# Splitting the shared key/value projection into two stages, with V projected before K, on all engines

A Trainium2 kernel in raw Bass, reviewed for correctness before it was run.

## The reference

~~~python
import math
import jax
import jax.numpy as jnp
from jax import lax
import numpy as np
D_MODEL = 1024
BATCH = 1
SEQ = 512
DEPTH = 2
DEC_BATCH = 1
DEC_SEQ = 64
PAST_LEN = 1024
CHUNK = 64
N_A = DEPTH // 2
N_B = DEPTH - N_A
GROUP = 16
N_GROUPS = D_MODEL // GROUP
P_STATE = 64
HEAD_DIM = 64
V_DIM = 2 * HEAD_DIM
N_HEADS = D_MODEL // V_DIM
D_FF = ((8 * D_MODEL // 3 + 127) // 128) * 128
ROPE_THETA = 10000.0
Q_BLOCK = 128
ALPHA = (2 * DEPTH) ** 0.25
BETA = (8 * DEPTH) ** -0.25
LN_EPS = 1e-5
RMS_EPS = 1e-5
kernel_name = 'yoco_s5_diffattn_streaming_step'
def layer_norm(x, g, b):
    xf = x.astype(jnp.float32)
    mu = jnp.mean(xf, axis=-1, keepdims=True)
    var = jnp.mean(jnp.square(xf - mu), axis=-1, keepdims=True)
    return ((xf - mu) * lax.rsqrt(var + LN_EPS) * g + b).astype(x.dtype)
def swiglu(x, w_in, w_out):
    a, gate = jnp.split(x @ w_in, 2, axis=-1)
    return (jax.nn.silu(a) * gate) @ w_out
def rope(x, pos):
    half = HEAD_DIM // 2
    inv = ROPE_THETA ** (-jnp.arange(half, dtype=jnp.float32) / half)
    ang = pos.astype(jnp.float32)[:, None] * inv[None, :]
    cos = jnp.cos(ang)[:, None, :]
    sin = jnp.sin(ang)[:, None, :]
    xf = x.astype(jnp.float32)
    x1, x2 = xf[..., :half], xf[..., half:]
    return jnp.concatenate([x1 * cos - x2 * sin, x1 * sin + x2 * cos], axis=-1).astype(x.dtype)
def s5_discretise(a_re, a_im, log_dt, b_re, b_im):
    f32 = jnp.float32
    lam_re = jnp.minimum(a_re.astype(f32), -1e-4)
    lam_im = a_im.astype(f32)
    dt = jnp.exp(log_dt.astype(f32))[:, None]
    mag = jnp.exp(lam_re * dt)
    lb_re = mag * jnp.cos(lam_im * dt)
    lb_im = mag * jnp.sin(lam_im * dt)
    den = lam_re * lam_re + lam_im * lam_im
    n_re = lb_re - 1.0
    c_re = (n_re * lam_re + lb_im * lam_im) / den
    c_im = (lb_im * lam_re - n_re * lam_im) / den
    b_re = b_re.astype(f32)
    b_im = b_im.astype(f32)
    bb_re = c_re[..., None] * b_re - c_im[..., None] * b_im
    bb_im = c_re[..., None] * b_im + c_im[..., None] * b_re
    return lb_re, lb_im, bb_re, bb_im
def complex_affine_combine(e1, e2):
    a1r, a1i, b1r, b1i = e1
    a2r, a2i, b2r, b2i = e2
    return (a2r * a1r - a2i * a1i,
            a2r * a1i + a2i * a1r,
            a2r * b1r - a2i * b1i + b2r,
            a2r * b1i + a2i * b1r + b2i)
def s5_mixer(x, h0_re, h0_im, a_re, a_im, log_dt, b_re, b_im, c_re, c_im, d_skip, w_glu):
    B, L, _ = x.shape
    f32 = jnp.float32
    lb_re, lb_im, bb_re, bb_im = s5_discretise(a_re, a_im, log_dt, b_re, b_im)
    c_re = c_re.astype(f32)
    c_im = c_im.astype(f32)
    blk = min(CHUNK, L)
    n_blk = L // blk
    u = x.astype(f32)
    u_blocks = u.reshape(B, n_blk, blk, N_GROUPS, GROUP).transpose(1, 0, 2, 3, 4)
    def block_step(carry, u_blk):
        h_re, h_im = carry
        bu_re = jnp.einsum('gpc,btgc->btgp', bb_re, u_blk)
        bu_im = jnp.einsum('gpc,btgc->btgp', bb_im, u_blk)
        bu_re = bu_re.at[:, 0].add(lb_re * h_re - lb_im * h_im)
        bu_im = bu_im.at[:, 0].add(lb_re * h_im + lb_im * h_re)
        a_r = jnp.broadcast_to(lb_re, bu_re.shape)
        a_i = jnp.broadcast_to(lb_im, bu_im.shape)
        _, _, hs_re, hs_im = lax.associative_scan(complex_affine_combine, (a_r, a_i, bu_re, bu_im), axis=1)
        y_blk = jnp.einsum('gcp,btgp->btgc', c_re, hs_re) - jnp.einsum('gcp,btgp->btgc', c_im, hs_im)
        return (hs_re[:, -1], hs_im[:, -1]), y_blk
    (h_re, h_im), y = lax.scan(block_step, (h0_re.astype(f32), h0_im.astype(f32)), u_blocks)
    y = y.transpose(1, 0, 2, 3, 4).reshape(B, L, D_MODEL) + d_skip.astype(f32) * u
    z = jax.nn.gelu(y).astype(x.dtype)
    out, gate = jnp.split(z @ w_glu, 2, axis=-1)
    return out * jax.nn.sigmoid(gate), h_re, h_im
def shared_kv(h, pos, w_kv):
    B, L, _ = h.shape
    k, v = jnp.split(h @ w_kv, 2, axis=-1)
    k = rope(k.reshape(B, L, 2 * N_HEADS, HEAD_DIM), pos).reshape(B, L, N_HEADS, 2, HEAD_DIM)
    return k, v.reshape(B, L, N_HEADS, V_DIM)
def diff_attend(q, q_pos, segments, lam):
    scale = HEAD_DIM ** -0.5
    scores = []
    for k, _, k_pos in segments:
        s = jnp.einsum('bqhmd,bkhmd->bhmqk', q, k).astype(jnp.float32) * scale
        visible = (k_pos[None, :] // CHUNK) <= (q_pos[:, None] // CHUNK)
        scores.append(jnp.where(visible, s, -1e30))
    p = jax.nn.softmax(jnp.concatenate(scores, axis=-1), axis=-1)
    p = p[:, :, 0] - lam * p[:, :, 1]
    out = 0.0
    start = 0
    for k, v, _ in segments:
        n = k.shape[1]
        out = out + jnp.einsum('bhqk,bkhe->bqhe', p[..., start:start + n].astype(v.dtype), v)
        start += n
    return out
def diff_attention(x, pos, k_sh, v_sh, k_past, v_past, pos_past, w_q, lam_vec, subln_g, w_o, layer_idx):
    B, L, _ = x.shape
    q = rope((x @ w_q).reshape(B, L, 2 * N_HEADS, HEAD_DIM), pos).reshape(B, L, N_HEADS, 2, HEAD_DIM)
    lam_init = 0.8 - 0.6 * math.exp(-0.3 * layer_idx)
    lv = lam_vec.astype(jnp.float32)
    lam = jnp.exp(jnp.sum(lv[0] * lv[1])) - jnp.exp(jnp.sum(lv[2] * lv[3])) + lam_init
    segments = [(k_sh, v_sh, pos)]
    if k_past is not None:
        segments = [(k_past, v_past, pos_past)] + segments
    if L <= Q_BLOCK:
        o = diff_attend(q, pos, segments, lam)
    else:
        n_qb = L // Q_BLOCK
        q_blocks = q.reshape(B, n_qb, Q_BLOCK, N_HEADS, 2, HEAD_DIM).transpose(1, 0, 2, 3, 4, 5)
        pos_blocks = pos.reshape(n_qb, Q_BLOCK)
        o = lax.map(lambda qp: diff_attend(qp[0], qp[1], segments, lam), (q_blocks, pos_blocks))
        o = o.transpose(1, 0, 2, 3, 4).reshape(B, L, N_HEADS, V_DIM)
    of = o.astype(jnp.float32)
    of = of * lax.rsqrt(jnp.mean(of * of, axis=-1, keepdims=True) + RMS_EPS) * subln_g * (1.0 - lam_init)
    return of.astype(x.dtype).reshape(B, L, D_MODEL) @ w_o
def run_trunk(x, pos, h0_re, h0_im, k_past, v_past, pos_past, w):
    new_re, new_im = [], []
    k_sh = v_sh = None
    for l in range(DEPTH):
        if l == N_A:
            k_sh, v_sh = shared_kv(x, pos, w['attn_w_kv'])
        g, b = w['ln_g'][l], w['ln_b'][l]
        x = layer_norm(ALPHA * x + 0.5 * swiglu(x, w['ffn_w_in'][l, 0], w['ffn_w_out'][l, 0]), g[0], b[0])
        if l < N_A:
            y, hr, hi = s5_mixer(x, h0_re[l], h0_im[l], w['ssm_a_re'][l], w['ssm_a_im'][l], w['ssm_log_dt'][l],
                                 w['ssm_b_re'][l], w['ssm_b_im'][l], w['ssm_c_re'][l], w['ssm_c_im'][l],
                                 w['ssm_d'][l], w['ssm_w_glu'][l])
            new_re.append(hr)
            new_im.append(hi)
        else:
            j = l - N_A
            y = diff_attention(x, pos, k_sh, v_sh, k_past, v_past, pos_past, w['attn_w_q'][j], w['attn_lam'][j],
                               w['attn_subln_g'][j], w['attn_w_o'][j], l)
        x = layer_norm(ALPHA * x + y, g[1], b[1])
        x = layer_norm(ALPHA * x + 0.5 * swiglu(x, w['ffn_w_in'][l, 1], w['ffn_w_out'][l, 1]), g[2], b[2])
    return x, jnp.stack(new_re), jnp.stack(new_im), k_sh, v_sh
def setup_inputs(seed: int = 0) -> dict:
    key = jax.random.key(seed)
    ks = jax.random.split(key, 24)
    f32 = jnp.float32
    def nrm(k, shape, s):
        return jax.random.normal(k, shape, f32) * s
    D = D_MODEL
    x_prompt = nrm(ks[0], (BATCH, SEQ, D), 1.0)
    x_sample = nrm(ks[1], (DEC_BATCH, DEC_SEQ, D), 1.0)
    cache_k = nrm(ks[2], (DEC_BATCH, PAST_LEN, N_HEADS, 2, HEAD_DIM), 1.0)
    cache_v = nrm(ks[3], (DEC_BATCH, PAST_LEN, N_HEADS, V_DIM), 1.0)
    state_ssm_re = nrm(ks[4], (N_A, DEC_BATCH, N_GROUPS, P_STATE), 0.1)
    state_ssm_im = nrm(ks[5], (N_A, DEC_BATCH, N_GROUPS, P_STATE), 0.1)
    ln_g = 1.0 + nrm(ks[6], (DEPTH, 3, D), 0.01)
    ln_b = nrm(ks[7], (DEPTH, 3, D), 0.01)
    ffn_w_in = nrm(ks[8], (DEPTH, 2, D, 2 * D_FF), D ** -0.5)
    ffn_w_out = nrm(ks[9], (DEPTH, 2, D_FF, D), (D_FF ** -0.5) * BETA)
    ssm_a_re = -0.5 + nrm(ks[10], (N_A, N_GROUPS, P_STATE), 0.01)
    ssm_a_im = math.pi * jnp.arange(P_STATE, dtype=f32) + nrm(ks[11], (N_A, N_GROUPS, P_STATE), 0.01)
    ssm_log_dt = jax.random.uniform(ks[12], (N_A, N_GROUPS), f32, math.log(1e-3), math.log(1e-1))
    ssm_b_re = nrm(ks[13], (N_A, N_GROUPS, P_STATE, GROUP), (2 * GROUP) ** -0.5)
    ssm_b_im = nrm(ks[14], (N_A, N_GROUPS, P_STATE, GROUP), (2 * GROUP) ** -0.5)
    ssm_c_re = nrm(ks[15], (N_A, N_GROUPS, GROUP, P_STATE), P_STATE ** -0.5)
    ssm_c_im = nrm(ks[16], (N_A, N_GROUPS, GROUP, P_STATE), P_STATE ** -0.5)
    ssm_d = nrm(ks[17], (N_A, D), 1.0)
    glu_scale = jnp.concatenate([jnp.full((D,), BETA, f32), jnp.ones((D,), f32)])
    ssm_w_glu = nrm(ks[18], (N_A, D, 2 * D), D ** -0.5) * glu_scale
    attn_w_q = nrm(ks[19], (N_B, D, D), D ** -0.5)
    kv_scale = jnp.concatenate([jnp.ones((D,), f32), jnp.full((D,), BETA, f32)])
    attn_w_kv = nrm(ks[20], (D, 2 * D), D ** -0.5) * kv_scale
    attn_lam = nrm(ks[21], (N_B, 4, HEAD_DIM), 0.1)
    attn_subln_g = 1.0 + nrm(ks[22], (N_B, V_DIM), 0.01)
    attn_w_o = nrm(ks[23], (N_B, D, D), (D ** -0.5) * BETA)
    return {'x_prompt': x_prompt, 'x_sample': x_sample, 'cache_k': cache_k, 'cache_v': cache_v,
            'state_ssm_re': state_ssm_re, 'state_ssm_im': state_ssm_im,
            'ln_g': ln_g, 'ln_b': ln_b, 'ffn_w_in': ffn_w_in, 'ffn_w_out': ffn_w_out,
            'ssm_a_re': ssm_a_re, 'ssm_a_im': ssm_a_im, 'ssm_log_dt': ssm_log_dt,
            'ssm_b_re': ssm_b_re, 'ssm_b_im': ssm_b_im, 'ssm_c_re': ssm_c_re, 'ssm_c_im': ssm_c_im,
            'ssm_d': ssm_d, 'ssm_w_glu': ssm_w_glu,
            'attn_w_q': attn_w_q, 'attn_w_kv': attn_w_kv, 'attn_lam': attn_lam,
            'attn_subln_g': attn_subln_g, 'attn_w_o': attn_w_o}
def reference(x_prompt, x_sample, cache_k, cache_v, state_ssm_re, state_ssm_im,
              ln_g, ln_b, ffn_w_in, ffn_w_out,
              ssm_a_re, ssm_a_im, ssm_log_dt, ssm_b_re, ssm_b_im, ssm_c_re, ssm_c_im, ssm_d, ssm_w_glu,
              attn_w_q, attn_w_kv, attn_lam, attn_subln_g, attn_w_o):
    w = {'ln_g': ln_g, 'ln_b': ln_b, 'ffn_w_in': ffn_w_in, 'ffn_w_out': ffn_w_out,
         'ssm_a_re': ssm_a_re, 'ssm_a_im': ssm_a_im, 'ssm_log_dt': ssm_log_dt,
         'ssm_b_re': ssm_b_re, 'ssm_b_im': ssm_b_im, 'ssm_c_re': ssm_c_re, 'ssm_c_im': ssm_c_im,
         'ssm_d': ssm_d, 'ssm_w_glu': ssm_w_glu,
         'attn_w_q': attn_w_q, 'attn_w_kv': attn_w_kv, 'attn_lam': attn_lam,
         'attn_subln_g': attn_subln_g, 'attn_w_o': attn_w_o}
    b_p, l_p, _ = x_prompt.shape
    pos_p = jnp.arange(l_p, dtype=jnp.int32)
    h0 = jnp.zeros((N_A, b_p, N_GROUPS, P_STATE), jnp.float32)
    y_prompt, p_ssm_re, p_ssm_im, p_k, p_v = run_trunk(x_prompt, pos_p, h0, h0, None, None, None, w)
    past = cache_k.shape[1]
    pos_past = jnp.arange(past, dtype=jnp.int32)
    pos_s = past + jnp.arange(x_sample.shape[1], dtype=jnp.int32)
    y_sample, s_ssm_re, s_ssm_im, s_k, s_v = run_trunk(x_sample, pos_s, state_ssm_re, state_ssm_im,
                                                       cache_k, cache_v, pos_past, w)
    return (y_prompt, y_sample, p_ssm_re, p_ssm_im, p_k, p_v, s_ssm_re, s_ssm_im, s_k, s_v)
_drawn_inputs = setup_inputs
def setup_inputs(seed=0):
    import zlib
    import numpy as np
    out = dict(_drawn_inputs(seed))
    spreads = {}
    factors = {'ssm_a_re': 3.982, 'ssm_c_re': 5.007, 'ssm_c_im': 5.048, 'attn_subln_g': 8.0}
    for name, (base, spread) in spreads.items():
        noise = np.random.default_rng([zlib.crc32(name.encode()), seed]).standard_normal(out[name].shape)
        drawn = base * np.exp(spread * noise) if base else spread * noise
        out[name] = jnp.asarray(drawn.astype(out[name].dtype))
    for name, factor in factors.items():
        out[name] = (out[name] * factor).astype(out[name].dtype)
    return out
~~~

## The kernel before

This version passed the check below.

Parts that the change does not touch are left out, as marked.

~~~python
import math
from contextlib import ExitStack
import numpy as np
import concourse.bass as bass
from concourse import mybir
F32 = mybir.dt.float32
F32R = mybir.dt.float32r
I32 = mybir.dt.int32
ALU = mybir.AluOpType
ACT = mybir.ActivationFunctionType
AX = mybir.AxisListType
P = 128
D = 1024
DT = D // P
SEQ, DEC, PAST = 512, 64, 1024
T = SEQ + DEC
DEPTH = 2
FF = ((8 * D // 3 + 127) // 128) * 128
FT = FF // P
CHUNK = 64
HD, NH = 64, 8
GROUPS, GC, PS = 64, 16, 64
NPAIR = GROUPS // 2
ALPHA = (2 * DEPTH) ** 0.25
LN_EPS = RMS_EPS = 1e-5
SCALE = HD ** -0.5
TT = [(i * P, min(P, T - i * P)) for i in range(5)]
CS = (slice(0, 2 * P), slice(2 * P, T))
NT = (2 * P, T - 2 * P)
NMAX = max(NT)
TILES_OF = ((0, 1), (2, 3, 4))
BLK = 4
GB = 16
NGRP = (NT[0] // (BLK * GB), NT[1] // (BLK * GB))
NBLK = (NT[0] // BLK, NT[1] // BLK)
LEVELS = 4
PARTS = (8, 7, 7)
KMAX = 8
RAWS, WS, PSS = 4, 3, 4
FIRST, ROWS = {}, []
def _stage(key, count, k):
    FIRST[key] = len(ROWS)
    ROWS.extend([k] * count)
def _ffn(f, h, parts=(0, 1, 2), held=False):
    for p in parts:
        _stage(("in", f, h, p), 2 * PARTS[p], DT)
        if not (held and p == parts[-1]):
            _stage(("out", f, h, p), DT, PARTS[p])
_ffn(0, 0)
_ffn(0, 1, held=True)
_stage(("glu", 0), 2 * DT, DT)
_stage(("out", 0, 1, 2), DT, PARTS[2])
_ffn(1, 0)
_stage(("glu", 1), 2 * DT, DT)
_stage(("kv", 0), 2 * DT, DT)
_ffn(1, 1)
_ffn(2, 0)
_stage(("kv", 1), 2 * DT, DT)
_ffn(2, 1)
for _h in range(2):
    _stage(("q", _h), DT, DT)
for _h in range(2):
    _stage(("o", _h), DT, DT)
for _h in range(2):
    _ffn(3, _h)
N_TILES = len(ROWS)
HID = {}
for _f in range(4):
    for _h in range(2):
        for _p in range(len(PARTS)):
            HID[_f, _h, _p] = (2 * _f + _h) * FT + sum(PARTS[:_p])
X_IN, X_GELU, X_LN1, X_LN2, X_LN3, X_ATT, X_LN4 = (8 * i for i in range(7))
X_OF_FFN = (X_IN, X_LN1, X_LN2, X_LN4)
LN_TURN = {(0, 0): 0, (1, 0): 1, (0, 1): 2, (2, 0): 3, (1, 1): 4, (2, 1): 5}
for _l in range(3, 6):
    for _h in range(2):
        LN_TURN[_l, _h] = 2 * _l + _h
LN_OF_FFN = (0, 2, 3, 5)
TWO_PI_1 = 6.28125
TWO_PI_2 = float(np.float32(2 * math.pi - TWO_PI_1))
TWO_PI_3 = float(2 * math.pi - TWO_PI_1 - TWO_PI_2)
LN2_1 = 0.693359375
LN2_2 = math.log(2) - LN2_1
ROUND = 1.5 * 2.0 ** 23
LAM_INIT = 0.8 - 0.6 * math.exp(-0.3 * 1)
def wait(eng, sem, value):
    if value > 0:
        eng.wait_ge(sem, value)
def chained(*works):
# ... lines 90 to 119 left out
def build(nc, x_prompt, x_sample, cache_k, cache_v, state_re, state_im, ln_g, ln_b, w_in, w_out,
# ... lines 121 to 124 left out
    with ctx:
        def sem(name):
            return ctx.enter_context(nc.semaphore(name))
        start = (nc.sbuf_base + 31) // 32 * 32
        room = nc.sbuf_usable_end - start - 64
        ctx.enter_context(nc.sbuf_tensor("slab", [P, room], mybir.dt.uint8))
# ... lines 131 to 146 left out
        raw = [keep(f"raw{s}", [P, KMAX, P]) for s in range(RAWS)]
        wh = [keep(f"wh{s}", [P, KMAX, P], F32R) for s in range(WS)]
        wl = [keep(f"wl{s}", [P, KMAX, P], F32R) for s in range(WS)]
        ones = keep("ones", [P, P])
        maskrow = keep("maskrow", [1, P + CHUNK])
# ... lines 152 to 213 left out
        kt_at = km.at
        kT = km("kT", [P, NH, T])
        vt_at = km.at
        vtok = km("vtok", [P, 5, D])
# ... lines 218 to 252 left out
        ps = ctx.enter_context(nc.psum_tensor("tile_ps", [P, PSS, 512], F32))
        misc = ctx.enter_context(nc.psum_tensor("misc", [P, 4, 512], F32))
        mflat = misc[:].rearrange("p b n -> p (b n)")
        scr_w = nc.dram_tensor("scr_w", [DT, P, 2 * 4 * P], F32).ap()
        scr_c = nc.dram_tensor("scr_c", [DT, P, 2 * 4 * BLK * 32], F32).ap()
        scr_t = nc.dram_tensor("scr_t", [DT, P, 4 * BLK * 32], F32).ap()
# ... lines 259 to 261 left out
        tile_done = sem("tile_done")
        drained = [sem(f"drained{s}") for s in range(PSS)]
        hh_ready = sem("hh_ready")
        hl_ready = sem("hl_ready")
# ... lines 266 to 291 left out
        glu_v = w_glu.rearrange("a (k p) c -> (a p) k c", p=P)
        kv_v = w_kv.rearrange("(k p) c -> p k c", p=P)
        q_v = w_q.rearrange("a (k p) c -> (a p) k c", p=P)
        o_v = w_o.rearrange("a (k p) c -> (a p) k c", p=P)
# ... lines 296 to 303 left out
        def sp_in(sp, f, h, p):
            n, f0 = FIRST["in", f, h, p], sum(PARTS[:p])
            for i in range(PARTS[p]):
                sp_tile(sp, n + 2 * i, w_in_v[f // 2, f % 2], (f0 + i) * P)
                sp_tile(sp, n + 2 * i + 1, w_in_v[f // 2, f % 2], (FT + f0 + i) * P)
        def sp_out(sp, f, h, p):
            n, f0 = FIRST["out", f, h, p], sum(PARTS[:p])
            for d in range(DT):
                sp_tile(sp, n + d, w_out_v[f // 2, f % 2][:, f0:f0 + PARTS[p]], d * P)
        def sp_ffn(sp, f, h, held=False):
            for p in range(len(PARTS)):
                sp_in(sp, f, h, p)
                if not (held and p == len(PARTS) - 1):
                    sp_out(sp, f, h, p)
        def sp_plain(sp, key, view, count, after=None):
            for i in range(count):
                sp_tile(sp, FIRST[key] + i, view, i * P)
                if after is not None and i == 6:
                    after(sp)
        def sp_glu(sp, h):
            for i in range(DT):
                n = FIRST["glu", h] + 2 * i
                sp_tile(sp, n, glu_v, i * P + D)
                sp_tile(sp, n + 1, glu_v, i * P)
        def act_hi(act, n):
            if n < N_TILES:
                k = ROWS[n]
                act.wait_ge(w_loaded[n % RAWS], 16 * (n // RAWS) + 16)
                wait(act, tile_done, n - WS + 1)
                nc.scalar.copy(wh[n % WS][:, 0:k, :], raw[n % RAWS][:, 0:k, :]).then_inc(w_hi, 1)
        def dve_lo(dve, n):
            if n < N_TILES:
                k = ROWS[n]
                dve.wait_ge(w_hi, n + 1)
                nc.vector.tensor_tensor(wl[n % WS][:, 0:k, :], raw[n % RAWS][:, 0:k, :],
                                        wh[n % WS][:, 0:k, :].bitcast(F32), ALU.subtract).then_inc(w_lo, 1)
        def act_drained(act, n):
            if n:
                act.wait_ge(drained[(n - 1) % PSS], (n - 1) // PSS + 1)
        def pe_tile(pe, n, h, hi, lo, ready=None, have=0):
            pe.wait_ge(w_lo, n + 1)
            wait(pe, drained[n % PSS], n // PSS)
            o, w = ps[:, n % PSS, 0:NT[h]], n % WS
            for kk in range(ROWS[n]):
                if ready is not None:
# ... lines 349 to 354 left out
        def bank(n, h):
            return ps[:, n % PSS, 0:NT[h]]
        def pe_plain(pe, key, h, count, have, beside=None):
            for i in range(count):
                pe_tile(pe, FIRST[key] + i, h, xh[h], xl[h], None if i else x_ready[h], have)
                step(beside)
        def pe_in(pe, f, h, p, beside=None):
            for i in range(2 * PARTS[p]):
                pe_tile(pe, FIRST["in", f, h, p] + i, h, xh[h], xl[h], None if i or p else x_ready[h], X_OF_FFN[f])
                step(beside)
        def pe_out(pe, f, h, p, beside=None):
            for d in range(DT):
                pe_tile(pe, FIRST["out", f, h, p] + d, h, hh, hl, None if d else hl_ready, HID[f, h, p])
                step(beside)
        def act_in(act, f, h, p, beside=None):
            N = NT[h]
            for i in range(PARTS[p]):
                n = FIRST["in", f, h, p] + 2 * i
                act.wait_ge(tile_done, n + 1)
                act_drained(act, n)
                nc.scalar.activation(sil[:, 0:N], bank(n, h), ACT.Silu).then_inc(drained[n % PSS], 1)
                act_hi(act, n + WS)
                step(beside)
                act_hi(act, n + 1 + WS)
                act.wait_ge(drained[(n + 1) % PSS], (n + 1) // PSS + 1)
                nc.scalar.copy(hh[:, i, 0:N], hf[:, 0:N]).then_inc(hh_ready, 1)
                step(beside)
        def act_out(act, f, h, p, beside=None):
            act_prepare(act, ("out", f, h, p), DT, beside)
        def act_prepare(act, key, count, beside):
            for i in range(count):
                act_hi(act, FIRST[key] + i + WS)
                step(beside)
        def dve_in(dve, f, h, p, beside=None):
            N = NT[h]
            for i in range(PARTS[p]):
                n = FIRST["in", f, h, p] + 2 * i
                dve_lo(dve, n + WS)
                step(beside)
                dve.wait_ge(tile_done, n + 2)
                dve.wait_ge(drained[n % PSS], n // PSS + 1)
                wait(dve, hl_ready, HID[f, h, p] + i)
                nc.vector.scalar_tensor_tensor(out=hf[:, 0:N], in0=sil[:, 0:N], scalar=0.5, in1=bank(n + 1, h),
                                               op0=ALU.mult, op1=ALU.mult).then_inc(drained[(n + 1) % PSS], 1)
                dve_lo(dve, n + 1 + WS)
                step(beside)
        def dve_out(dve, f, h, p, beside=None):
            dve_add(dve, ("out", f, h, p), h, 1.0 if p else ALPHA, beside)
        def dve_add(dve, key, h, alpha, beside=None):
            for d in range(DT):
                n = FIRST[key] + d
                dve.wait_ge(tile_done, n + 1)
                nc.vector.scalar_tensor_tensor(out=r[:, d, CS[h]], in0=r[:, d, CS[h]], scalar=alpha, in1=bank(n, h),
                                               op0=ALU.mult, op1=ALU.add).then_inc(drained[n % PSS], 1)
                dve_lo(dve, n + WS)
                step(beside)
        halves_issued, hl_issued, sums_issued, squares_issued, lows_issued = [0], [0], [0], [0], [0, 0]
# ... lines 412 to 420 left out
        def pool_in(pool, f, h, p, beside=None):
            N = NT[h]
# ... lines 423 to 430 left out
        def pool_out(pool, f, h, p, beside=None):
            for d in range(DT):
                if p == len(PARTS) - 1:
                    n = FIRST["out", f, h, p] + d
                    pool_sum(pool, LN_OF_FFN[f], h, d, drained[n % PSS], n // PSS + 1)
                step(beside)
        def pool_sum(pool, ln, h, d, ready, count):
# ... lines 438 to 448 left out
        LN_STEPS = 12
# ... lines 450 to 580 left out
        N_SMALL = 16 * 22
# ... lines 582 to 607 left out
        def dve_setup(dve):
            V = nc.vector
# ... lines 610 to 612 left out
            for d in range(0, DT, 2):
# ... lines 614 to 616 left out
                if d < 2:
                    dve_lo(dve, 0)
            dve_lo(dve, 1)
            dve_lo(dve, 2)
        def act_setup(act):
            act_hi(act, 0)
# ... lines 623 to 658 left out
        REST = 18
# ... lines 660 to 676 left out
        def dve_rest(dve):
            V = nc.vector
# ... lines 679 to 700 left out
        def v_exp(dve, out, x_, a, b, c, kint=kint[:, :]):
            V = nc.vector
# ... lines 703 to 717 left out
        def v_cmul(dve, orr, oi, ar, ai, br, bi, t0, t1, by=1):
            V = nc.vector
# ... lines 720 to 736 left out
        LAM, ANGLES, PARAMS = 5, 6, 19
        def dve_lam(dve):
            V = nc.vector
            X = [tmp[:, i, :] for i in range(20)]
# ... lines 741 to 750 left out
        def dve_params(dve):
            V = nc.vector
            X = [tmp[:, i, :] for i in range(20)]
# ... lines 754 to 808 left out
        def dve_powers(dve):
            V = nc.vector
# ... lines 811 to 833 left out
        def dve_tables(dve):
            V = nc.vector
# ... lines 836 to 856 left out
        def pool_tables(pool):
            G = nc.gpsimd
# ... lines 859 to 951 left out
        TABLES = 5 * DT + 5
# ... lines 953 to 968 left out
        SCAN = (10, 11)
        INPUTS = 4
# ... lines 971 to 983 left out
        Y_DVE = ((0, 0), (0, 1), (0, 2), (0, 3))
        Y_ACT = tuple((jj, q) for jj in (1, 2, 3) for q in range(4))
# ... lines 986 to 999 left out
        def dve_scan(dve, h, grp):
            V, G = nc.vector, NGRP[h]
            X = hs[:, grp].rearrange("p r q g i -> p (r q) g i")
# ... lines 1003 to 1077 left out
        SCAN_ROOM = (2000, 2200)
# ... lines 1079 to 1214 left out
        def act_glu(act, h, beside=None):
            for d in range(DT):
                n = FIRST["glu", h] + 2 * d
                act.wait_ge(tile_done, n + 1)
                act_drained(act, n)
                nc.scalar.activation(sil[:, 0:NT[h]], bank(n, h), ACT.Sigmoid).then_inc(drained[n % PSS], 1)
                act_hi(act, n + WS)
                step(beside)
                act_hi(act, n + 1 + WS)
                step(beside)
        def dve_glu(dve, h, beside=None):
            N = NT[h]
            dve.wait_ge(hl_ready, HID[h, 1 - h, 2] + PARTS[2])
            for d in range(DT):
                n = FIRST["glu", h] + 2 * d
                dve_lo(dve, n + WS)
                step(beside)
                dve.wait_ge(tile_done, n + 2)
                dve.wait_ge(drained[n % PSS], n // PSS + 1)
                wait(dve, glu_z, DT * h + d)
                nc.vector.tensor_tensor(hf[:, 0:N], sil[:, 0:N], bank(n + 1, h), ALU.mult
                                        ).then_inc(drained[(n + 1) % PSS], 1)
                dve_lo(dve, n + 1 + WS)
                dve.wait_ge(drained[(n + 1) % PSS], (n + 1) // PSS + 1)
                nc.vector.scalar_tensor_tensor(out=r[:, d, CS[h]], in0=r[:, d, CS[h]], scalar=ALPHA, in1=hf[:, 0:N],
                                               op0=ALU.mult, op1=ALU.add).then_inc(glu_z, 1)
# ... lines 1241 to 1252 left out
        s_vc = sem("v_rows_copied")
        s_kout = [sem(f"k_stored{s}") for s in range(2)]
        s_cs = sem("rotations_loaded")
        def act_rope(act, key, h, done, beside=None):
            for j in range(NH):
                n = FIRST[key] + j
                act.wait_ge(tile_done, n + 1)
                wait(act, s_rope, done + j)
                if j == 0:
                    act_drained(act, n)
                for a, b in ((0, 32), (32, 0), (64, 96), (96, 64)):
                    nc.scalar.copy(sil[a:a + 32, 0:NT[h]], ps[b:b + 32, n % PSS, 0:NT[h]]).then_inc(s_swap, 1)
                act_hi(act, n + WS)
                step(beside)
        def dve_rope(dve, key, h, done, dst, beside=None):
            N = NT[h]
            dve.wait_ge(s_cs, 32)
            for j in range(NH):
                n = FIRST[key] + j
                dve.wait_ge(s_swap, 4 * (done + j) + 4)
                nc.vector.tensor_tensor(hf[:, 0:N], bank(n, h), cosT[:, CS[h]], ALU.mult
                                        ).then_inc(drained[n % PSS], 1)
                nc.vector.tensor_tensor(sil[:, 0:N], sil[:, 0:N], sinT[:, CS[h]], ALU.mult).then_inc(s_rot, 1)
                dve.wait_ge(drained[n % PSS], n // PSS + 1)
                dve.wait_ge(s_rot, done + j + 1)
                nc.vector.tensor_tensor(dst[:, j, CS[h]], hf[:, 0:N], sil[:, 0:N], ALU.add).then_inc(s_rope, 1)
                dve_lo(dve, n + WS)
                dve.wait_ge(s_rope, done + j + 1)
                step(beside)
        def act_v(act, h, beside=None):
            for j in range(NH):
                n = FIRST["kv", h] + NH + j
                act.wait_ge(tile_done, n + 1)
                nc.scalar.copy(vT[:, j, CS[h]], bank(n, h)).then_inc(drained[n % PSS], 1)
                act_hi(act, n + WS)
                step(beside)
        def dve_v(dve, h, beside=None):
            for j in range(NH):
                dve_lo(dve, FIRST["kv", h] + NH + j + WS)
                step(beside)
        def pe_kv_rows(pe, h):
            for i in TILES_OF[h]:
                t0, n = TT[i]
                wait(pe, s_kc, i)
                if i == TILES_OF[h][0]:
                    pe.wait_ge(s_rope, NH * (h + 1))
                    if h:
                        pe.wait_ge(ln_sd, LN_TURN[3, 0] + 1)
                for j in range(NH):
                    mm = nc.tensor.transpose(mflat[0:n, j * P:(j + 1) * P], kT[:, j, t0:t0 + n], ident[:])
                mm.then_inc(s_kvt, 1)
                yield
                wait(pe, s_vc, i)
                if i == TILES_OF[h][0]:
                    for n_ in range(FIRST["kv", h] + 2 * NH - PSS, FIRST["kv", h] + 2 * NH):
                        pe.wait_ge(drained[n_ % PSS], n_ // PSS + 1)
                for j in range(NH):
                    mm = nc.tensor.transpose(mflat[0:n, 1024 + j * P:1024 + (j + 1) * P], vT[:, j, t0:t0 + n],
                                             ident[:])
                mm.then_inc(s_kvt, 1)
                yield from idle(3)
        def act_kv_rows(act, h):
            for i in TILES_OF[h]:
                t0, n = TT[i]
                yield
                act.wait_ge(s_kvt, 2 * i + 1)
                wait(act, s_kout[i % 2], 16 * (i // 2))
                nc.scalar.copy(ktok[i % 2][0:n, :], mflat[0:n, 0:1024]).then_inc(s_kc, 1)
                yield
                act.wait_ge(s_kc, i + 1)
                kd = (p_k[0, t0:t0 + n] if i < 4 else s_k[0]).rearrange("t h m d -> t (h m d)")
                act.dma_start(kd, ktok[i % 2][0:n, :]).then_inc(s_kout[i % 2], 16)
                yield
                act.wait_ge(s_vc, i + 1)
                vd = (p_v[0, t0:t0 + n] if i < 4 else s_v[0]).rearrange("t h e -> t (h e)")
                act.dma_start(vd, vtok[0:n, i, :]).then_inc(s_out, 16)
                yield
        def dve_kv_rows(dve, h):
            if h:
                nc.vector.memset(vtok[DEC:P, 4, :], 0.0)
            for i in TILES_OF[h]:
                t0, n = TT[i]
                yield from idle(2)
                dve.wait_ge(s_kvt, 2 * i + 2)
                nc.vector.tensor_copy(vtok[0:n, i, :], mflat[0:n, 1024:2048]).then_inc(s_vc, 1)
                yield from idle(2)
        ITEMS = 4 * NH
# ... lines 1340 to 1379 left out
        ITEM = [(i, h) for pair in ((3, 0), (2, 1)) for h in range(NH) for i in pair]
        SQUARED = (3, 0, 1, 2)
# ... lines 1382 to 1384 left out
        OUT_AT = (3, 4, 5, 6)
# ... lines 1386 to 1399 left out
        def pool_attn(pool):
            G = nc.gpsimd
            pool.wait_ge(tile_done, FIRST["q", 1])
            for b in range(2):
                G.memset(qs[b][:].rearrange("p a b -> p (a b)"), 0.0).then_inc(s_zq, 1)
# ... lines 1405 to 1439 left out
        def pe_scores(pe, it):
# ... lines 1441 to 1446 left out
            if 2 <= it < 4:
                for n in range(FIRST["o", 0] - PSS + 2 * b, FIRST["o", 0] - PSS + 2 * b + 2):
                    pe.wait_ge(drained[n % PSS], n // PSS + 1)
            wait(pe, s_exp, 2 * it - 2)
            kn = (i + 1) * P
            for m in range(2):
                o = bank_pair(it)[:, m]
                nc.tensor.matmul(o[:, 0:kn], qs[b][:, m, :], head(kT, h, slice(0, kn)), start=True, stop=False)
                mm = nc.tensor.matmul(o[:, kn - CHUNK:kn], mask_q, mask_k, start=False, stop=True)
            mm.then_inc(s_sc, 1)
# ... lines 1457 to 1564 left out
        def dve_maxima(dve, it):
            V = nc.vector
# ... lines 1567 to 1572 left out
        def dve_combine(dve, it):
            V = nc.vector
# ... lines 1575 to 1590 left out
        def dve_attn(dve):
            V = nc.vector
# ... lines 1593 to 1664 left out
        def dve_attn_end(dve):
            V = nc.vector
# ... lines 1667 to 1708 left out
        def act_attn(act):
            A = nc.scalar
# ... lines 1711 to 1715 left out
            for it in range(ITEMS):
# ... lines 1717 to 1724 left out
                if it == 8:
                    act.wait_ge(s_rope, 4 * NH)
                    A.copy(kTs[:, :, :], kT[:, :, SEQ:T]).then_inc(s_kts, 1)
            evict(ITEMS - 1)
            def exps_s(h, b):
# ... lines 1730 to 1761 left out
        def sp_attn(sp):
            sp.wait_ge(tile_done, FIRST["q", 1])
            for h in range(NH + 1):
                if h < NH:
# ... lines 1766 to 1801 left out
        def pe_y_b(pe):
            pe.wait_ge(s_yca, 2)
            for n in range(N_TILES - PSS, N_TILES):
                pe.wait_ge(drained[n % PSS], n // PSS + 1)
            for d in range(DT):
                pe.wait_ge(ln_out, 8 * 11 + d + 1)
                for i in TILES_OF[1]:
                    mm = pe_y_rows(pe, i, d)
                    if d == DT - 1:
                        mm.then_inc(s_yt, 1)
        def act_y_b(act):
            for k, i in enumerate((2, 4)):
                act.wait_ge(s_yt, i + 1)
                n = TT[i][1]
                nc.scalar.copy(ytok[i][0:n, :], y_psum(i)).then_inc(s_yca, 1)
                act.wait_ge(s_yca, 3 + k)
                act.dma_start(y_prompt[0, TT[i][0]:TT[i][0] + n] if i < 4 else y_sample[0],
                              ytok[i][0:n, :]).then_inc(s_yo, 16)
        def dve_y_b(dve):
            dve.wait_ge(s_yt, 4)
            nc.vector.tensor_copy(ytok[3][:, :], y_psum(3)).then_inc(s_ycd, 1)
        def sp_y_b(sp):
            sp.wait_ge(s_ycd, 1)
            sp.dma_start(y_prompt[0, TT[3][0]:TT[3][0] + P], ytok[3][:, :]).then_inc(s_yo, 16)
        SECOND, LN0 = 20, 2 * FT + len(PARTS) * DT
        block = ctx.enter_context(nc.Block())
        @block.sync
        def _(sp):
            for i in TILES_OF[0]:
                rows_of_x(sp, i)
            sp_ffn(sp, 0, 0)
            sp_ffn(sp, 0, 1, held=True)
            sp_glu(sp, 0)
            sp_out(sp, 0, 1, 2)
            sp_ffn(sp, 1, 0)
            sp_glu(sp, 1)
            sp_plain(sp, ("kv", 0), kv_v, 2 * NH)
            sp_ffn(sp, 1, 1)
            sp_ffn(sp, 2, 0)
            sp_plain(sp, ("kv", 1), kv_v, 2 * NH)
            sp_ffn(sp, 2, 1)
            sp_plain(sp, ("q", 0), q_v, NH)
            sp_plain(sp, ("q", 1), q_v, NH)
            sp_plain(sp, ("o", 0), o_v, DT, after=sp_attn)
            sp_plain(sp, ("o", 1), o_v, DT)
            sp_ffn(sp, 3, 0)
            sp_ffn(sp, 3, 1)
            sp_y_b(sp)
            tables_stored(sp)
            sp.wait_ge(s_kout[0], 48)
            sp.wait_ge(s_kout[1], 32)
            sp.wait_ge(s_out, 16 * (4 + 5))
            sp.wait_ge(s_yo, 80)
        @block.scalar
        def _(act):
            def ffn(f, h, beside=None, parts=(0, 1, 2), held=False):
                for p in parts:
                    act_in(act, f, h, p, beside)
                    if not (held and p == parts[-1]):
                        act_out(act, f, h, p, beside)
            def trig():
                yield from idle(ANGLES)
                act_trig(act)
                yield
            act_setup(act)
            tables = chained(idle(13), paced(trig(), PARAMS), paced(act_tables(act), TABLES))
            beside = together(act_small(act), tables, chained(idle(SECOND), act_second(act)),
                              chained(idle(LN0), act_ln(act, 0, 0), act_s5(act, 0)))
            ffn(0, 0, beside)
            ffn(0, 1, beside, held=True)
            finish(beside)
            act_glu(act, 0)
            beside = act_ln(act, 1, 0, X_LN1)
            act_out(act, 0, 1, 2, beside)
            finish(beside)
            beside = chained(act_ln(act, 0, 1), act_s5(act, 1))
            ffn(1, 0, beside)
            finish(beside)
            act.dma_start(cosT[:, :], rope_cos).then_inc(s_cs, 16)
            act.dma_start(sinT[:, :], rope_sin).then_inc(s_cs, 16)
            beside = act_ln(act, 2, 0, X_LN2)
            act_glu(act, 1, beside)
            finish(beside)
            beside = act_ln(act, 1, 1, X_LN1)
            act_rope(act, ("kv", 0), 0, 0, beside)
            act_v(act, 0, beside)
            finish(beside)
            beside = act_kv_rows(act, 0)
            ffn(1, 1, beside)
            finish(beside)
            beside = act_ln(act, 2, 1, X_LN2)
            ffn(2, 0, beside)
            finish(beside)
            act_rope(act, ("kv", 1), 1, NH)
            act_v(act, 1)
            beside = chained(act_ln(act, 3, 0, X_LN3), act_kv_rows(act, 1))
            ffn(2, 1, beside)
            finish(beside)
            beside = act_ln(act, 3, 1, X_LN3)
            act_rope(act, ("q", 0), 0, 2 * NH, beside)
            finish(beside)
            beside = act_attn_start(act)
            act_rope(act, ("q", 1), 1, 3 * NH, beside)
            finish(beside)
            act_attn(act)
            beside = act_attn_end(act)
            act_prepare(act, ("o", 0), DT, beside)
            finish(beside)
            beside = act_ln(act, 4, 0, X_LN4)
            act_prepare(act, ("o", 1), DT, beside)
            finish(beside)
            beside = act_ln(act, 4, 1, X_LN4)
            ffn(3, 0, beside)
            finish(beside)
            beside = chained(act_ln(act, 5, 0), act_y_a(act))
            ffn(3, 1, beside)
            finish(beside)
            finish(act_ln(act, 5, 1))
            act_y_b(act)
        @block.vector
        def _(dve):
            def ffn(f, h, beside=None, held=False):
                for p in range(len(PARTS)):
                    dve_in(dve, f, h, p, beside)
                    if not (held and p == len(PARTS) - 1):
                        dve_out(dve, f, h, p, beside)
            dve_setup(dve)
            tables = chained(idle(13), paced(dve_params(dve), PARAMS),
                             paced(together(dve_tables(dve), dve_powers(dve)), TABLES))
            beside = together(chained(dve_rest(dve), dve_lam(dve)), tables, chained(idle(SECOND), dve_second(dve)),
                              chained(idle(LN0), dve_ln(dve, 0, 0), dve_s5(dve, 0)))
            ffn(0, 0, beside)
            ffn(0, 1, beside, held=True)
            finish(beside)
            dve_glu(dve, 0)
            beside = dve_ln(dve, 1, 0)
            dve_out(dve, 0, 1, 2, beside)
            finish(beside)
            beside = chained(dve_ln(dve, 0, 1), dve_s5(dve, 1))
            ffn(1, 0, beside)
            finish(beside)
            beside = dve_ln(dve, 2, 0)
            dve_glu(dve, 1, beside)
            finish(beside)
            beside = dve_ln(dve, 1, 1)
            dve_rope(dve, ("kv", 0), 0, 0, kT, beside)
            dve_v(dve, 0, beside)
            finish(beside)
            beside = dve_kv_rows(dve, 0)
            ffn(1, 1, beside)
            finish(beside)
            beside = dve_ln(dve, 2, 1)
            ffn(2, 0, beside)
            finish(beside)
            dve_rope(dve, ("kv", 1), 1, NH, kT)
            dve_v(dve, 1)
            beside = chained(dve_ln(dve, 3, 0), dve_kv_rows(dve, 1))
            ffn(2, 1, beside)
            finish(beside)
            dve.wait_ge(s_kout[0], 48)
            dve.wait_ge(s_kout[1], 32)
            beside = dve_ln(dve, 3, 1)
            dve_rope(dve, ("q", 0), 0, 2 * NH, qT, beside)
            finish(beside)
            beside = dve_attn_start(dve)
            dve_rope(dve, ("q", 1), 1, 3 * NH, qT, beside)
            finish(beside)
            dve_attn(dve)
            beside = dve_attn_end(dve)
            dve_add(dve, ("o", 0), 0, ALPHA, beside)
            finish(beside)
            beside = dve_ln(dve, 4, 0)
            dve_add(dve, ("o", 1), 1, ALPHA, beside)
            finish(beside)
            beside = dve_ln(dve, 4, 1)
            ffn(3, 0, beside)
            finish(beside)
            beside = dve_ln(dve, 5, 0)
            ffn(3, 1, beside)
            finish(beside)
            finish(dve_ln(dve, 5, 1))
            dve_y_b(dve)
        @block.gpsimd
        def _(pool):
            def ffn(f, h, beside=None, held=False):
                for p in range(len(PARTS)):
                    pool_in(pool, f, h, p, beside)
                    if not (held and p == len(PARTS) - 1):
                        pool_out(pool, f, h, p, beside)
            def o_sums(h, beside=None):
                for d in range(DT):
                    n = FIRST["o", h] + d
                    pool_sum(pool, 4, h, d, drained[n % PSS], n // PSS + 1)
                    step(beside)
            pool_setup(pool)
# ... lines 1997 to 2007 left out
            finish(beside)
            beside = pool_ln(pool, 2, 0, X_LN2)
            pool_glu(pool, 1, beside)
            finish(beside)
            finish(pool_ln(pool, 1, 1, X_LN1))
            ffn(1, 1)
            beside = pool_ln(pool, 2, 1, X_LN2)
            ffn(2, 0, beside)
            finish(beside)
# ... lines 2017 to 2025 left out
            beside = pool_ln(pool, 4, 1, X_LN4)
            ffn(3, 0, beside)
            finish(beside)
            beside = pool_ln(pool, 5, 0)
            ffn(3, 1, beside)
            finish(beside)
            finish(pool_ln(pool, 5, 1))
        @block.tensor
        def _(pe):
            def ffn(f, h, beside=None, held=False):
                for p in range(len(PARTS)):
                    pe_in(pe, f, h, p, beside)
                    if not (held and p == len(PARTS) - 1):
                        pe_out(pe, f, h, p, beside)
            pe_setup(pe)
            beside = together(pe_rest(pe), chained(idle(13 + PARAMS), pe_tables(pe)), chained(idle(SECOND), pe_second(pe)),
                              chained(idle(LN0), pe_ln(pe, 0, 0), pe_s5(pe, 0)))
            ffn(0, 0, beside)
            ffn(0, 1, beside, held=True)
            finish(beside)
            pe_plain(pe, ("glu", 0), 0, 2 * DT, X_GELU)
            beside = pe_ln(pe, 1, 0)
            pe_out(pe, 0, 1, 2, beside)
            finish(beside)
            beside = chained(pe_ln(pe, 0, 1), pe_s5(pe, 1))
            ffn(1, 0, beside)
            finish(beside)
            beside = pe_ln(pe, 2, 0)
            pe_plain(pe, ("glu", 1), 1, 2 * DT, X_GELU, beside)
            finish(beside)
            beside = pe_ln(pe, 1, 1)
            pe_plain(pe, ("kv", 0), 0, 2 * NH, X_LN2, beside)
            finish(beside)
            beside = pe_kv_rows(pe, 0)
            ffn(1, 1, beside)
            finish(beside)
            beside = pe_ln(pe, 2, 1)
            ffn(2, 0, beside)
            finish(beside)
            pe_plain(pe, ("kv", 1), 1, 2 * NH, X_LN2)
            beside = chained(pe_ln(pe, 3, 0), pe_kv_rows(pe, 1))
            ffn(2, 1, beside)
            finish(beside)
            beside = pe_ln(pe, 3, 1)
            pe_plain(pe, ("q", 0), 0, NH, X_LN3, beside)
            finish(beside)
            beside = pe_attn_start(pe)
            pe_plain(pe, ("q", 1), 1, NH, X_LN3, beside)
            finish(beside)
            pe_attn(pe)
            beside = pe_attn_end(pe)
            pe_plain(pe, ("o", 0), 0, DT, X_ATT, beside)
            finish(beside)
            beside = pe_ln(pe, 4, 0)
            pe_plain(pe, ("o", 1), 1, DT, X_ATT, beside)
            finish(beside)
            beside = pe_ln(pe, 4, 1)
            ffn(3, 0, beside)
            finish(beside)
            beside = chained(pe_ln(pe, 5, 0), pe_y_a(pe))
            ffn(3, 1, beside)
            finish(beside)
            finish(pe_ln(pe, 5, 1))
            pe_y_b(pe)
def rope_tables():
    half = HD // 2
    inv = (10000.0 ** (-np.arange(half) / half)).astype(np.float32)
    pos = np.concatenate([np.arange(SEQ), PAST + np.arange(DEC)]).astype(np.float32)
    ang = (inv[:, None] * pos[None, :]).astype(np.float32)
    c, s = np.cos(ang).astype(np.float32), np.sin(ang).astype(np.float32)
    return {"rope_cos": np.concatenate([c, c, c, c]), "rope_sin": np.concatenate([-s, s, -s, s])}
_INS = ["x_prompt", "x_sample", "cache_k", "cache_v", "state_ssm_re", "state_ssm_im", "ln_g", "ln_b",
# ... lines 2098 to 2100 left out
_OUTS = [(1, SEQ, D), (1, DEC, D), (1, 1, GROUPS, PS), (1, 1, GROUPS, PS), (1, SEQ, NH, 2, HD),
         (1, SEQ, NH, 2 * HD), (1, 1, GROUPS, PS), (1, 1, GROUPS, PS), (1, DEC, NH, 2, HD),
         (1, DEC, NH, 2 * HD)]
def kernel(**inputs):
# ... lines 2105 to 2111 left out
    for name in _INS + list(consts):
        a = _np.ascontiguousarray(inputs[name] if name in inputs else consts[name])
        arrays[f"in_{name}_dram"] = a
        args.append(nc.dram_tensor(f"in_{name}_dram", a.shape, _mybir.dt.from_np(a.dtype), kind="ExternalInput").ap())
    for i, shape in enumerate(_OUTS):
        args.append(nc.dram_tensor(f"out_{i}_dram", shape, F32, kind="ExternalOutput").ap())
# ... lines 2118 to 2121 left out
~~~

## The change

The shared K/V projection of each token half was one stage of sixteen weight tiles: eight K tiles with rotation, then eight V tiles. The change makes two stages and runs V first, so that the plain V copies out of PSUM come early and K with its rotation comes last. The tile list, the weight loads (`kv_v[:, :, D:]` for V), the PE stages, the ACT and DVE drains and the wait on drained V tiles in `pe_kv_rows` all follow the new order. Tile counts and all later tile numbers stay as they were.

~~~diff
--- before.py
+++ after.py
@@ -51,12 +51,14 @@
 _stage(("glu", 0), 2 * DT, DT)
 _stage(("out", 0, 1, 2), DT, PARTS[2])
 _ffn(1, 0)
 _stage(("glu", 1), 2 * DT, DT)
-_stage(("kv", 0), 2 * DT, DT)
+_stage(("v", 0), NH, DT)
+_stage(("k", 0), NH, DT)
 _ffn(1, 1)
 _ffn(2, 0)
-_stage(("kv", 1), 2 * DT, DT)
+_stage(("v", 1), NH, DT)
+_stage(("k", 1), NH, DT)
 _ffn(2, 1)
 for _h in range(2):
     _stage(("q", _h), DT, DT)
 for _h in range(2):
@@ -1280,16 +1282,16 @@
                 dve.wait_ge(s_rope, done + j + 1)
                 step(beside)
         def act_v(act, h, beside=None):
             for j in range(NH):
-                n = FIRST["kv", h] + NH + j
+                n = FIRST["v", h] + j
                 act.wait_ge(tile_done, n + 1)
                 nc.scalar.copy(vT[:, j, CS[h]], bank(n, h)).then_inc(drained[n % PSS], 1)
                 act_hi(act, n + WS)
                 step(beside)
         def dve_v(dve, h, beside=None):
             for j in range(NH):
-                dve_lo(dve, FIRST["kv", h] + NH + j + WS)
+                dve_lo(dve, FIRST["v", h] + j + WS)
                 step(beside)
         def pe_kv_rows(pe, h):
             for i in TILES_OF[h]:
                 t0, n = TT[i]
@@ -1303,9 +1305,9 @@
                 mm.then_inc(s_kvt, 1)
                 yield
                 wait(pe, s_vc, i)
                 if i == TILES_OF[h][0]:
-                    for n_ in range(FIRST["kv", h] + 2 * NH - PSS, FIRST["kv", h] + 2 * NH):
+                    for n_ in range(FIRST["v", h] + NH - PSS, FIRST["v", h] + NH):
                         pe.wait_ge(drained[n_ % PSS], n_ // PSS + 1)
                 for j in range(NH):
                     mm = nc.tensor.transpose(mflat[0:n, 1024 + j * P:1024 + (j + 1) * P], vT[:, j, t0:t0 + n],
                                              ident[:])
@@ -1834,12 +1836,14 @@
             sp_glu(sp, 0)
             sp_out(sp, 0, 1, 2)
             sp_ffn(sp, 1, 0)
             sp_glu(sp, 1)
-            sp_plain(sp, ("kv", 0), kv_v, 2 * NH)
+            sp_plain(sp, ("v", 0), kv_v[:, :, D:], NH)
+            sp_plain(sp, ("k", 0), kv_v, NH)
             sp_ffn(sp, 1, 1)
             sp_ffn(sp, 2, 0)
-            sp_plain(sp, ("kv", 1), kv_v, 2 * NH)
+            sp_plain(sp, ("v", 1), kv_v[:, :, D:], NH)
+            sp_plain(sp, ("k", 1), kv_v, NH)
             sp_ffn(sp, 2, 1)
             sp_plain(sp, ("q", 0), q_v, NH)
             sp_plain(sp, ("q", 1), q_v, NH)
             sp_plain(sp, ("o", 0), o_v, DT, after=sp_attn)
@@ -1882,19 +1886,19 @@
             beside = act_ln(act, 2, 0, X_LN2)
             act_glu(act, 1, beside)
             finish(beside)
             beside = act_ln(act, 1, 1, X_LN1)
-            act_rope(act, ("kv", 0), 0, 0, beside)
             act_v(act, 0, beside)
+            act_rope(act, ("k", 0), 0, 0, beside)
             finish(beside)
             beside = act_kv_rows(act, 0)
             ffn(1, 1, beside)
             finish(beside)
             beside = act_ln(act, 2, 1, X_LN2)
             ffn(2, 0, beside)
             finish(beside)
-            act_rope(act, ("kv", 1), 1, NH)
             act_v(act, 1)
+            act_rope(act, ("k", 1), 1, NH)
             beside = chained(act_ln(act, 3, 0, X_LN3), act_kv_rows(act, 1))
             ffn(2, 1, beside)
             finish(beside)
             beside = act_ln(act, 3, 1, X_LN3)
@@ -1943,19 +1947,19 @@
             beside = dve_ln(dve, 2, 0)
             dve_glu(dve, 1, beside)
             finish(beside)
             beside = dve_ln(dve, 1, 1)
-            dve_rope(dve, ("kv", 0), 0, 0, kT, beside)
             dve_v(dve, 0, beside)
+            dve_rope(dve, ("k", 0), 0, 0, kT, beside)
             finish(beside)
             beside = dve_kv_rows(dve, 0)
             ffn(1, 1, beside)
             finish(beside)
             beside = dve_ln(dve, 2, 1)
             ffn(2, 0, beside)
             finish(beside)
-            dve_rope(dve, ("kv", 1), 1, NH, kT)
             dve_v(dve, 1)
+            dve_rope(dve, ("k", 1), 1, NH, kT)
             beside = chained(dve_ln(dve, 3, 0), dve_kv_rows(dve, 1))
             ffn(2, 1, beside)
             finish(beside)
             dve.wait_ge(s_kout[0], 48)
@@ -2053,17 +2057,19 @@
             beside = pe_ln(pe, 2, 0)
             pe_plain(pe, ("glu", 1), 1, 2 * DT, X_GELU, beside)
             finish(beside)
             beside = pe_ln(pe, 1, 1)
-            pe_plain(pe, ("kv", 0), 0, 2 * NH, X_LN2, beside)
+            pe_plain(pe, ("v", 0), 0, NH, X_LN2, beside)
+            pe_plain(pe, ("k", 0), 0, NH, X_LN2, beside)
             finish(beside)
             beside = pe_kv_rows(pe, 0)
             ffn(1, 1, beside)
             finish(beside)
             beside = pe_ln(pe, 2, 1)
             ffn(2, 0, beside)
             finish(beside)
-            pe_plain(pe, ("kv", 1), 1, 2 * NH, X_LN2)
+            pe_plain(pe, ("v", 1), 1, NH, X_LN2)
+            pe_plain(pe, ("k", 1), 1, NH, X_LN2)
             beside = chained(pe_ln(pe, 3, 0), pe_kv_rows(pe, 1))
             ffn(2, 1, beside)
             finish(beside)
             beside = pe_ln(pe, 3, 1)
~~~

## The check

The check is the build for the chip, then a run in the instruction-level simulator with its race detector on. The run must end, and the outputs must be finite and agree with the reference within bounds. The ways it can end:

A. it passes
B. a data race: two accesses to the same memory (SBUF, PSUM or DRAM) that nothing orders, a PSUM bank conflict among them
C. a semaphore race: a wait that different increments can meet, or an increment or clear that is not ordered with a wait and can change what the wait sees
D. deadlock or hang: instructions wait on each other for ever, whether the build finds the cycle, the simulator stops, or the run times out
E. NaN or inf turns up in an output or on the way
F. wrong values: finite, but they differ from the reference by more than the check allows
G. a read of memory that was never written or still holds another tile's data, or an access out of bounds
H. the build refuses the kernel: no space, an operand or instruction that the hardware rules do not allow, or a check of the builder such as low-precision accumulation
I. the chip stops the program with an error

## The review, before the run

**Numbering.** FT is 22, so an FFN half takes 68 tiles. That gives `("v",0)` 236–243, `("k",0)` 244–251, ffn(1,1) from 252, `("v",1)` 388–395, `("k",1)` 396–403 and ffn(2,1) from 404. The order of `_stage` agrees with SP, PE, ACT and DVE. Columns `D:` are V in the reference, so the slice is right.

**Weight pipeline.** `act_v`/`dve_v` and `act_rope`/`dve_rope` each prepare tile n+WS once per tile, so the `w_hi`, `w_lo` and `tile_done` counts are unchanged. No new cycle of waits appears.

**vT into PE.** `pe_kv_rows` now waits for the last four tiles of `("v", h)`, one per bank. ACT drains V in order, so all of vT is covered. kT is still covered by `s_rope >= NH * (h + 1)`.

**PSUM banks.** Each tile is drained once: V by the ACT copy, K by DVE's cosine product. DVE reads a K bank only after the four swaps (`s_swap`), so no two engines share a bank there.

**sil on entry to the K rotation.** `act_drained` at j = 0 now names the last V tile, which ACT drained itself. The last earlier reader is DVE's GLU product on tile 235. PE tile 239 reuses that bank and waits for that drain. ACT waits for `tile_done` of 244, so this entry is ordered.

**sil on exit from the K rotation.** This place deserves the least trust. For the last K head, n = 403, DVE issues three operations:
- `hf = bank * cosT`, which raises `drained[3]` to 101;
- `sil = sil * sinT`, which raises `s_rot`;
- `kT = hf + sil`, which raises `s_rope` to 16.

The next user of `sil` is `act_in` of ffn(2,1), tile 404: `nc.scalar.activation(sil[:, 0:N], bank(n, h), ACT.Silu)`. ACT has these waits before it:
- `tile_done >= 405`. PE's tile 404 needs `w_lo >= 405`, and `dve_lo(404)` is issued at K head j = 5. It needs tile 400 drained, which is j = 4. It also needs `x_ready[1]` at X_LN2, which tile 388 already needed.
- `act_drained(404)`, which is `drained[3] >= 101`. The first of the three operations satisfies it.
- `s_rope >= 15` from its own last `act_rope` trip, which covers only the previous head.
- `act_hi(406)`, which waits for a load and for `tile_done` of tile 403.

None of these covers the sine product or the sum of the last head. The ACT write of `sil` is therefore unordered with DVE's read and write of `sil`, and with DVE's later read of it. `act_kv_rows` and `act_ln` in `beside` are stepped only after the Silu. PE's `s_rope` wait in `pe_kv_rows` also comes after its first FFN tile.

In the old order K was 388–395 and V 396–403. `dve_lo(404)` then sat in `dve_v`, behind `dve.wait_ge(s_rope, done+j+1)` of the last head. `w_lo` → PE → `tile_done` thus ordered the Silu after the rotation. Moving K last removes that indirect edge.

The same hole follows `("k",0)` at tile 252. LN(1,1) runs beside that stage, but `LN_STEPS = 12` fits in the sixteen steps of V and K, so it probably adds no edge after the last head. The second half has no LN beside it at all.

The overlap is also plausible in time: one ACT weight copy of 1024 elements separates swap and Silu, against three DVE operations of 320 elements. The last head of K could come out wrong.

**hf.** DVE waits on `s_rope` before it writes `hf` again, so it is safe.

**Not visible.** The memory under `vT` is now written eight tiles earlier. Hidden code could also still name `FIRST["kv", ...]`.

Chances: A 7%, B 83%, C 2%, D 2%, E 1%, F 2%, G 1%, H 2%, I 0%.
Forecast: B

## The result

The version failed with a data race.

~~~text
RaceCondition: Single-core race (core 0)
WRITE(vT_143) without proper synchronization with prior op READ(strow_133) that updates stored to 32, but this WRITE only waited on stored >= 0. The prior op is SDMA packets on HWDGE queue of Activation (qActDynamicHW) engines 0,1,2,3,4,5,6,7,8,9,10,11,12,13,14,15 (#98 on engine 0).
Prior Instruction I-3077 : ACT DMACopy out=[dt.float32@out_3_dram_set:[[128, 32], [1, 128]]] in=[dt.float32@strow_133_set+128:[[512, 32], [1, 128]]] queue=qActDynamicHW mode=Copy oob_is_err=True cce_op=AluOpType.bypass single_packet=False ant_dge_precooked=True  update:S[stored]+=16
Current Instruction I-3270 : ACT TensorCopy wait:S[tile_done]>=243 out=[dt.float32@vT_143_set+3456:[[4608, 128], [1, 256]]] in=[dt.float32@tile_ps_set+1024:[[2048, 128], [1, 256]]]  update:S[drained2]++1
~~~

## The repair

A later version passed the same check. Against the failing version:

~~~diff
--- before.py
+++ after.py
@@ -1881,29 +1881,32 @@
             beside = chained(act_ln(act, 0, 1), act_s5(act, 1))
             ffn(1, 0, beside)
             finish(beside)
             act.dma_start(cosT[:, :], rope_cos).then_inc(s_cs, 16)
             act.dma_start(sinT[:, :], rope_sin).then_inc(s_cs, 16)
             beside = act_ln(act, 2, 0, X_LN2)
             act_glu(act, 1, beside)
             finish(beside)
             beside = act_ln(act, 1, 1, X_LN1)
+            act.wait_ge(s_out, 64)
             act_v(act, 0, beside)
             act_rope(act, ("k", 0), 0, 0, beside)
             finish(beside)
+            act.wait_ge(s_rope, NH)
             beside = act_kv_rows(act, 0)
             ffn(1, 1, beside)
             finish(beside)
             beside = act_ln(act, 2, 1, X_LN2)
             ffn(2, 0, beside)
             finish(beside)
             act_v(act, 1)
             act_rope(act, ("k", 1), 1, NH)
+            act.wait_ge(s_rope, 2 * NH)
             beside = chained(act_ln(act, 3, 0, X_LN3), act_kv_rows(act, 1))
             ffn(2, 1, beside)
             finish(beside)
             beside = act_ln(act, 3, 1, X_LN3)
             act_rope(act, ("q", 0), 0, 2 * NH, beside)
             finish(beside)
             beside = act_attn_start(act)
             act_rope(act, ("q", 1), 1, 3 * NH, beside)
             finish(beside)
~~~

## Which parts matter

Each of these was run through the same check:

- only the part of the repair at lines 1890 to 1890 (from `act_v(act, 0, beside)`) of the failing version: failed with a data race ("RaceCondition: Single-core race (core 0) / WRITE(sil_76) without proper synchronization with prior op READ(sil_76) which is DVE instruction #1139, but this WRITE is only synchronized with DVE instructions through #1137. / Prior Instruction I-8137 : DVE TensorTensor wait:S[sine_part]>=8 out=[dt.float32@kT_140_set+4032:[[4608, 128], [1, 256]]] in=[dt.float32@hf_77_set:[[320, 128], [1, 256]], dt.float32@sil_76_set:[[320, 128], [1, 256]]] op=AluOpType.add  update:S[heads_rotated]++1")
- only the part of the repair at lines 1893 to 1893 (from `beside = act_kv_rows(act, 0)`) of the failing version: failed with a data race, as before
- only the part of the repair at lines 1901 to 1901 (from `beside = chained(act_ln(act, 3, 0, X_LN3), act_kv_rows(act, 1))`) of the failing version: failed with a data race, as before
- the repair without its part at lines 1890 to 1890 (from `act_v(act, 0, beside)`) of the failing version: failed with a data race, as before
- the repair without its part at lines 1893 to 1893 (from `beside = act_kv_rows(act, 0)`) of the failing version: failed with a data race ("RaceCondition: Single-core race (core 0) / WRITE(sil_76) without proper synchronization with prior op READ(sil_76) which is DVE instruction #1139, but this WRITE is only synchronized with DVE instructions through #1137. / Prior Instruction I-8138 : DVE TensorTensor wait:S[sine_part]>=8 out=[dt.float32@kT_140_set+4032:[[4608, 128], [1, 256]]] in=[dt.float32@hf_77_set:[[320, 128], [1, 256]], dt.float32@sil_76_set:[[320, 128], [1, 256]]] op=AluOpType.add  update:S[heads_rotated]++1")
- the repair without its part at lines 1901 to 1901 (from `beside = chained(act_ln(act, 3, 0, X_LN3), act_kv_rows(act, 1))`) of the failing version: failed with a data race ("RaceCondition: Single-core race (core 0) / WRITE(sil_76) without proper synchronization with prior op READ(sil_76) which is DVE instruction #1434, but this WRITE is only synchronized with DVE instructions through #1432. / Prior Instruction I-8813 : DVE TensorTensor wait:S[sine_part]>=16 out=[dt.float32@kT_140_set+4288:[[4608, 128], [1, 320]]] in=[dt.float32@hf_77_set:[[320, 128], [1, 320]], dt.float32@sil_76_set:[[320, 128], [1, 320]]] op=AluOpType.add  update:S[heads_rotated]++1")

## Why

The change causes two separate races. Both come from putting V before K, and in both an order that the old sequence gave indirectly was lost.

**The race reported first: `vT` over `strow`.** The writer waits for `S[tile_done]>=243`, so n is 242, which is V head j = 6 (236 + 6). The output offset agrees: 3456 = 6 × 576. The writer is therefore `nc.scalar.copy(vT[:, j, CS[h]], bank(n, h))` in `act_v(act, 0, beside)`.

The earlier access is a DMA from the ACT queue that reads `strow` and stores it to `out_3`, which by `reference` is `p_ssm_im`. By the message the two share bytes; the lines that place `strow` are left out. The issue of a DMA does not mean that its reads are done, and the message says the copy "only waited on stored >= 0".

The old order did have a path, by inference only:
- Before `act_v`, ACT ran `act_rope`, with `wait(act, s_rope, done + j)`.
- `s_rope` rises only after `dve.wait_ge(s_cs, 32)` in `dve_rope`.
- Those 32 come from the `cosT` and `sinT` loads, issued on the same ACT queue. The Trainium skill, page "DMA: Bandwidth & Descriptors", says that an SDMA engine's semaphore write lands only after every earlier write of that engine.

With `act_v` first, ACT has not yet taken any of these waits. That the checker credits this path is not shown.

**The race behind it: `sil` after the last K head.** With only `act.wait_ge(s_out, 64)` added, the check reports `WRITE(sil_76)` against DVE #1139, "only synchronized with DVE instructions through #1137". Offset 4032 = 7 × 576 makes #1139 the `kT` sum of head 7 in half 0. Tile 251's cosine product raises `drained[3]` to 63, and `act_drained(act, 252)` waits for exactly that. The sine product and the sum come after it.

In the old order V followed K, so `dve_lo(252)` came after DVE's last `dve.wait_ge(s_rope, done + j + 1)`. `w_lo`, PE and `tile_done` carried that order to ACT. Now `dve_lo(252)` is issued at K head j = 5 (249 + 3).

**The repair.**
- `act.wait_ge(s_out, 64)` waits for all four stores ahead of the V row stores. The final `16 * (4 + 5)` counts those four plus five row stores. The full count is needed because they share one semaphore. `s_out` is taken to be the printed `stored`; its definition is left out.
- `act.wait_ge(s_rope, NH)` waits for the eighth sum of half 0. That sum itself waited on `s_rot`, so the sine product is covered too.
- `act.wait_ge(s_rope, 2 * NH)` does the same for half 1.

All three are real waits on the missing completions, so they cure the races. The runs show that each one is needed:
- Without line 1890, or with only 1893 or only 1901, the check fails as before.
- Without 1893, `sil` in half 0 fails.
- Without 1901, `sil` in half 1 fails at `kT` offset 4288 = 4032 + 256.

The tile numbering, the `kv_v[:, :, D:]` slice and the wait in `pe_kv_rows` needed no change.

The evidence does not settle whether any output value was wrong, since every failing run stopped at a race.

## On a chip

Yes, it can do harm: a DMA could store V data in place of state into `p_ssm_im`, and a Silu could overwrite `sil` before the last K head is summed. This rests on the code and on the Trainium skill, page "Trainium Architecture — The Big Picture", which calls unsynchronised concurrent access a real hazard. How often it would happen is not shown; the state stores probably have long finished by then, and the gap in time at `sil` is probably the shorter one.

## The review in hindsight

The letter was right, and the `sil` race it worked out is real. The deciding step was "`act_drained(404)`, which is `drained[3] >= 101`. The first of the three operations satisfies it." The partial runs confirm that step in both halves, with the synchronisation ending at the cosine product.

It was not the race that the check met first. That one got a single sentence, "The memory under `vT` is now written eight tiles earlier", filed under "Not visible". The placement of `strow` is indeed left out, so the exact pair could not be read off.

The review did not ask, for the first `vT` write, what it asked for `sil`: which waits did ACT pass before, and no longer passes? The answer was partly in view. `act_rope` held `wait(act, s_rope, done + j)`, behind `dve.wait_ge(s_cs, 32)`. The final `sp.wait_ge(s_out, 16 * (4 + 5))` shows four stores besides the V rows, with no wait in view before `act_v`.

## What to carry to other kernels

When two stages swap places, check both ends: list the waits that each engine passed before the first write of the stage now first, and after the last read of the stage now last. A buffer may have been safe only because a neighbouring stage carried an order that its own semaphore never stated. A PSUM-drained semaphore raised by the first of several instructions does not cover later ones that still use a shared scratch tile. Before a compute instruction writes memory that held the source of a store, make sure that it is ordered after that store's completion; where the store's own semaphore is to give that order, wait on its full count, taking in every store in flight that shares it and could land first.
